# A change to a kernel

A Trainium2 kernel in raw Bass. Each change is traced through the code before it is run; then its result is given, and at the end why.

## The inputs

From the reference program:

~~~python
D_MODEL = 1024
BATCH = 1
SEQ = 512
DEPTH = 2
DEC_BATCH = 8
DEC_SEQ = 1
PAST_LEN = 256
PAGE_SIZE = 128
N_HEADS = 16
HEAD_DIM = D_MODEL // N_HEADS
N_KV = 4
HPG = N_HEADS // N_KV
N_BRANCH = 3
CMP_BLOCK = 32
CMP_HIDDEN = HEAD_DIM
SEL_BLOCK = 64
TOP_N = 16
WINDOW = 512
N_BUCKETS = 32
MAX_EXACT = N_BUCKETS // 2
MAX_DISTANCE = 1024
CONV_W = 3
D_FF = 256 * ((8 * D_MODEL // 3 + 255) // 256)
N_A = DEPTH // 2
N_B = DEPTH - N_A
Q_BLOCK = 32
EPS = 1e-6
kernel_name = 'yoco_shortconv_nsa_decoder_step'
_drawn_inputs = setup_inputs
def setup_inputs(seed: int = 0) -> dict:
    key = jax.random.key(seed)
    ks = iter(jax.random.split(key, 40))
    D = D_MODEL
    def nrm(shape, scale):
        return jax.random.normal(next(ks), shape, jnp.float32) * scale
    n_pages = PAST_LEN // PAGE_SIZE
    n_used = DEC_BATCH * n_pages
    n_pool = n_used + n_used // 4
    win_buf = min(WINDOW, PAST_LEN)
    return {
        'x_prompt': nrm((BATCH, SEQ, D), 1.0),
        'x_sample': nrm((DEC_BATCH, DEC_SEQ, D), 1.0),
        'c_prompt': nrm((BATCH, D), 1.0),
        'c_sample': nrm((DEC_BATCH, D), 1.0),
        'cache_kv': nrm((n_pool, PAGE_SIZE, 4, N_KV, HEAD_DIM), 1.0),
        'cache_win': nrm((DEC_BATCH, win_buf, 2, N_KV, HEAD_DIM), 1.0),
        'state_conv_a': nrm((N_A, DEC_BATCH, CONV_W - 1, D), 1.0),
        'state_ffn_conv': nrm((DEPTH, DEC_BATCH, CONV_W - 1, 2 * D_FF), 1.0),
        'page_table': jax.random.permutation(next(ks), n_pool)[:n_used].reshape(DEC_BATCH, n_pages).astype(jnp.int32),
        'mod_w': nrm((DEPTH, 2, D, 3 * D), 0.5 * D ** -0.5),
        'mod_b': nrm((DEPTH, 2, 3 * D), 0.01),
        'norm_g': 1.0 + nrm((DEPTH, 4, D), 0.05),
        'a_w_in': nrm((N_A, D, 3 * D), D ** -0.5),
        'a_conv_w': nrm((N_A, CONV_W, D), CONV_W ** -0.5),
        'a_conv_b': nrm((N_A, D), 0.01),
        'a_w_out': nrm((N_A, D, D), D ** -0.5),
        'kv_mod_w': nrm((D, 2 * D), 0.5 * D ** -0.5),
        'kv_mod_b': nrm((2 * D,), 0.01),
        'kv_norm_g': 1.0 + nrm((D,), 0.05),
        'w_kv': nrm((D, 6 * N_KV * HEAD_DIM), D ** -0.5),
        'cmp_pe': nrm((2, CMP_BLOCK, HEAD_DIM), 0.1),
        'cmp_w1': nrm((2, CMP_BLOCK * HEAD_DIM, CMP_HIDDEN), (CMP_BLOCK * HEAD_DIM) ** -0.5),
        'cmp_w2': nrm((2, CMP_HIDDEN, HEAD_DIM), CMP_HIDDEN ** -0.5),
        'b_w_qg': nrm((N_B, D, N_HEADS * HEAD_DIM + N_BRANCH * N_HEADS), D ** -0.5),
        'b_w_out': nrm((N_B, N_HEADS * HEAD_DIM, D), (N_HEADS * HEAD_DIM) ** -0.5),
        'rel_bias': nrm((N_BUCKETS, N_HEADS), 0.5),
        'ffn_w_up': nrm((DEPTH, D, 2 * D_FF), D ** -0.5),
        'ffn_conv_w': nrm((DEPTH, CONV_W, 2 * D_FF), CONV_W ** -0.5),
        'ffn_conv_b': nrm((DEPTH, 2 * D_FF), 0.01),
        'ffn_w_down': nrm((DEPTH, D_FF, D), D_FF ** -0.5),
    }
def setup_inputs(seed=0):
    import zlib
    import numpy as np
    out = dict(_drawn_inputs(seed))
    spreads = {}
    factors = {'a_conv_b': 8.0, 'kv_mod_b': 4.819, 'ffn_conv_b': 8.0}
    for name, (base, spread) in spreads.items():
        noise = np.random.default_rng([zlib.crc32(name.encode()), seed]).standard_normal(out[name].shape)
        drawn = base * np.exp(spread * noise) if base else spread * noise
        out[name] = jnp.asarray(drawn.astype(out[name].dtype))
    for name, factor in factors.items():
        out[name] = (out[name] * factor).astype(out[name].dtype)
    return out
~~~

## The kernel

This version passes the check below. Parts that the changes do not touch are left out, as marked.

~~~python
import math
from contextlib import ExitStack
import numpy as np
import concourse.bass as bass
from concourse import mybir
D = 1024
NP = 512
NS = 8
NT = NP + NS
HALF = NT // 2
KT = D // 128
FF = 2816
# ... lines 13 to 75 left out
def decoder_step(nc, A, O):
# ... lines 77 to 83 left out
    with ctx:
        base = (nc.sbuf_base + 63) // 64 * 64
        at = [base]
        def place(name, shape, dt=f32, offset=None):
            n = int(np.prod(shape[1:])) * 4
            if offset is None:
# ... lines 90 to 97 left out
        h_hi, h_at = place("h_hi", (128, KT, NT), f32r)
        h_lo = keep("h_lo", 128, KT, NT, dt=f32r)
# ... lines 100 to 270 left out
        def site(k):
            b0 = 24 * k
            return modT[:, b0:b0 + 8, :], modT[:, b0 + 8:b0 + 16, :], modT[:, b0 + 16:b0 + 24, :] if k < 4 else None
        def turns(e, count, body, first=False):
# ... lines 275 to 304 left out
        names = """passed consts_in tables_in x_in tr_done tr_taken_a tr_taken_v ones_set tab_set prep_done
# ... lines 306 to 308 left out
            t_ready hf_ready hhi_ready hlo_ready x_updated dve_seq
            z_made mixed mix_hi mix_lo z10_kept ub_zero
            conv_done silu_done af_ready act_hi_done act_lo_done up10_kept
            s_tr s_taken s_out
            pe_in cmpw_in pages_in0 pages_in1 pages_in2 pages_in3 pages_in4 pages_in5 pages_in6 pages_in7
            w1_zero page_tr page_rows rt_rest hid_done hid_act hid_lin hid_tanh cmp_done cmp_kept pe_tr line_in
# ... lines 315 to 321 left out
        S = {n: sem(n) for n in names}
# ... lines 323 to 332 left out
        def w_wait(e, phase, i, s):
            e.wait_ge(S[f"w_landed{s}"], W0[phase] + WI[phase] * (i + 1))
# ... lines 335 to 343 left out
        def _(sp):
# ... lines 345 to 387 left out
            def weights(phase, i, s, src, first=False):
                if not first:
                    hold(sp, S["w_lo_ready"], UBASE[phase] + 2 * i + s - 1)
                k = KOF[phase]
# ... lines 392 to 405 left out
            def out_w(phase, view):
                def body(i, first):
                    for s in range(2):
                        weights(phase, i, s, view[:, :, bass.ds(256 * i + 128 * s, 128)])
                turns(sp, 4, body)
            def up_w(phase, l, hh, between=None):
                def body(i, first):
                    for s in range(2):
                        weights(phase, i, s, w_up[l, :, :, bass.ds((hh * FH + i) * 128 + s * FF, 128)])
                body(0, True)
                if between is not None:
                    between()
                with sp.Fori(1, FH) as i:
                    body(i, False)
            def ffn_w(l, between):
                for hh in range(2):
                    up_w(f"up{l}{hh}", l, hh, between if hh == 0 else None)
# ... lines 423 to 449 left out
            for c, slot in enumerate(KV_SLOTS):
                if c == 1:
                    sp.wait_ge(S["unit_done"], UBASE["kv"])
                    sp.dma_start(line2[:, :], A["c_line"]).then_inc(S["line_in"], 16)
                    for q in range(14, 16):
                        mod_weights(q)
                for s in range(2):
                    weights("kv", c, s, w_kv[:, :, 256 * slot + 128 * s:256 * slot + 128 * s + 128])
            sp.wait_ge(S["hlo_ready"], 27)
# ... lines 459 to 547 left out
        def _(pe):
# ... lines 549 to 577 left out
            def norm_sum(m):
                for src, name, value in ((sq, "sq_added", 8 * m + 7), (sqt[1], "sq_ready", 8 * m + 8)):
                    pe.wait_ge(S[name], value)
                    for hh in range(2):
                        last = mm(pn[:, PSO + HALF * hh:PSO + HALF * (hh + 1)], ones[:, :], src[:, HALF * hh:HALF * (hh + 1)],
                                  start=(src is sq), stop=(src is not sq))
                        if src is not sq:
                            last.then_inc(S["norm_done" if hh else "sq_added"], 1)
            def norm_tiles(m, tiles):
                for k in tiles:
                    pe.wait_ge(S["sq_ready"], 8 * m + k + 1)
                    for hh in range(2):
                        last = mm(pn[:, PSO + HALF * hh:PSO + HALF * (hh + 1)], ones[:, :], o[:, k, HALF * hh:HALF * (hh + 1)],
                                  start=(k == 0), stop=(k == KT - 1))
                        if hh == 0:
                            last.then_inc(S["sq_added"], 1)
                        elif k == KT - 1:
                            last.then_inc(S["norm_done"], 1)
            def mod_product(q, tiles=range(KT)):
                where = MODS[q][2]
                use = sum(1 for m in MODS[:q] if m[2] == where)
                pe.wait_ge(S[f"mod_in_{where}"], 16 * (use + 1))
                if q >= 2:
                    pe.wait_ge(S["mod_row"], q - 1)
                for k in tiles:
                    j = k % 4
                    last = mm(mod_places(q)[0][32 * j:32 * j + 32, :], PT[:, R_C + k:R_C + k + 249:8], mw[where][:, k, :],
                              start=(k < 4), stop=(k >= 4))
                if tiles[-1] == KT - 1:
                    last.then_inc(S["mod_done"], 1)
            def mod_transpose(q):
                row, tr = mod_places(q)[1:]
                pe.wait_ge(S["mod_row"], q + 1)
                if q >= 2:
                    pe.wait_ge(S["mod_kept"], q - 1)
                for t in range(4):
                    last = mm(tr[:, NC9 * t:NC9 * t + NC9], row[:, 128 * t:128 * t + 128], sel9[:, :], start=True, stop=True)
                last.then_inc(S["mod_t"], 1)
            def mod_pair(q):
# ... lines 617 to 640 stand in the diff
                    slot = s
                    if not (isinstance(n, int) and n < 2):
                        pe.wait_ge(S["out_taken"], n - 1)
                else:
# ... lines 645 to 650 stand in the diff
                        for h in hs:
                            for c in range(2):
                                last = mm(pu[slot][:, PSO + HALF * c:PSO + HALF * (c + 1)], w[:, k, :],
                                          h[:, k, HALF * c:HALF * (c + 1)],
# ... lines 655 to 664 stand in the diff
            def ffn(l, q):
# ... lines 666 to 679 stand in the diff
            def kept_rows(p):
                pe.wait_ge(S["up10_kept"], 44 * (p + 1))
                for k in range(5):
                    bank = pm[0] if k < 4 else pm[1]
                    last = nc.tensor.transpose(bank[0:88, 128 * (k % 4):128 * (k % 4) + 128],
                                               up10[:, 2 * k:2 * k + 2, :].rearrange("p a b -> p (a b)"), ident[:, :])
                last.then_inc(S["s_tr"], 1)
            def mix_in(i, first):
                for u in range(6):
                    unit("mix_in", 3 * i + u // 2, u % 2, h_hi, h_lo, waits=[("hlo_ready", 2)] if first and u == 0 else ())
                    if first and u == 2:
                        mod_pair(4)
            turns(pe, 4, mix_in, first=True)
            phase("mix_out", act_hi, act_lo, waits=[("mix_lo", 1)])
            pe.wait_ge(S["out_taken"], UBASE["up00"])
            pe.wait_ge(S["z10_kept"], KT)
            nc.tensor.transpose(pm[0][0:80, 0:128], z10[:, :, :].rearrange("p a b -> p (a b)"), ident[:, :])\
                .then_inc(S["s_tr"], 1)
            mod_boundary(6, 1)
            ffn(0, 1)
            pe.wait_ge(S["out_taken"], UBASE["kv"])
# ... lines 701 to 716 stand in the diff
            tiles = [okv[:, m, :] for m in range(8)] + [kT[:, m, :] for m in range(4)]
            ordered = [tiles[2 * KV_SLOTS.index(sl) + g] for sl in range(6) for g in range(2)]
            for s3 in range(3):
                for i in range(4):
                    tr_group([ordered[4 * s3 + k][:, 128 * i:128 * i + 128] for k in range(4)])
            for s3 in range(3):
                t = group[0]
                pe.wait_ge(S["tr_taken_a" if t % 2 == 0 else "tr_taken_v"], (t - 4) // 2 + 1)
                for k in range(4):
                    last = nc.tensor.transpose(banks[t % 4][0:NS, 128 * k:128 * k + 128], ordered[4 * s3 + k][:, NP:NT],
                                               ident[:, :])
                last.then_inc(S["tr_done"], 1)
                group[0] += 1
            pe.wait_ge(S["tr_taken_a"], 15)
            pe.wait_ge(S["tr_taken_v"], 15)
            def cached_pages(c):
                for n in range(8 * c, 8 * c + 8):
                    pe.wait_ge(S[f"pages_in{n % 8}"], 32 * (c + 1))
                    if n >= 2:
                        pe.wait_ge(S["page_rows"], n - 1)
                    for gp in range(2):
# ... lines 738 to 741 left out
            def hidden(c):
# ... lines 743 to 749 left out
                for r in range(32):
                    if c == 1 and r == 16:
                        mod_pair(18)
# ... lines 753 to 756 left out
            mod_product(16)
            mod_product(17)
            pe.wait_ge(S["hid_act"], 1)
            mm(pnb[1][:, 0:160], w2b[:, 0, :], hx[:, :, :], start=True, stop=True).then_inc(S["cmp_done"], 1)
            mod_transpose(16)
            mod_transpose(17)
# ... lines 763 to 772 left out
            for k in range(KT):
                pe.wait_ge(S["hlo_ready"], 9 * 3 + 2 + k)
                for w, hs in ((wg_hi, (h_hi, h_lo)), (wg_lo, (h_hi,))):
                    for h in hs:
                        for c in range(2):
                            last = mm(pu[1][0:48, PSO + HALF * c:PSO + HALF * (c + 1)], w[:, k, :],
                                      h[:, k, HALF * c:HALF * (c + 1)], start=(k == 0 and w is wg_hi and h is h_hi),
                                      stop=(k == KT - 1 and w is wg_lo))
# ... lines 781 to 789 left out
            for P in range(PAIRS):
                if P == 1:
                    pe.wait_ge(S["g_kept"], 1)
                unit("q", P // 2, P % 2, h_hi, h_lo)
# ... lines 794 to 859 left out
            mod_pair(20)
# ... lines 861 to 935 left out
            phase("attn_out", h_hi, h_lo)
            pe.wait_ge(S["out_taken"], UBASE["up10"])
            mod_boundary(22, 5)
# ... lines 939 to 941 left out
            pe.wait_ge(S["s_taken"], 3)
            for n in range(10):
# ... lines 944 to 946 left out
                for k in range(4):
                    pe.wait_ge(S["x_updated"], 9 * 3 + 4 * kk + k + 2)
# ... lines 949 to 956 left out
        def _(act):
            fn = nc.scalar.activation
            banks = [pnb[0], pnb[1], pm[0], pm[1]]
            def split_hi(phase, i, s, first=False):
                w_wait(act, phase, i, s)
                if not first:
                    act.wait_ge(S["unit_done"], UBASE[phase] + 2 * i + s - 1)
                k = KOF[phase]
                fn(w_hi[s][:, 0:k, :], w_raw[s][:, 0:k, :], ACT.Copy).then_inc(S["w_hi_ready"], 1)
            def rows(first, last):
                for q in range(first, last):
                    out, row, _ = mod_places(q)
                    act.wait_ge(S["mod_done"], q + 1)
                    if q >= 2:
                        act.wait_ge(S["mod_t"], q - 1)
                    fn(row, out, ACT.Copy).then_inc(S["mod_row"], 1)
            def squares(m, waits, between={}):
                for k in range(KT):
                    for name, value in waits(k):
                        act.wait_ge(S[name], value)
                    fn(o[:, k, :], x[:, k, :], ACT.Square).then_inc(S["sq_ready"], 1)
                    if k in between:
                        rows(between[k], between[k] + 1)
# ... lines 980 to 982 left out
            def affine(q, scale, shift, gates=None):
                for k in range(KT + 1):
                    if k < KT:
                        act.wait_ge(S["t_ready"], 8 * q + k + 1)
                        if 8 * q + k >= 3:
                            act.wait_ge(S["hlo_ready"], 9 * ((8 * q + k - 3) // 8) + (8 * q + k - 3) % 8 + 2)
                        fn(hfs[k % 3][:, 0:NP], nt[k % 2][:, 0:NP], ACT.Identity, bias=shift[:, k, 0:1], scale=scale[:, k, 0:1])\
                            .then_inc(S["hf_ready"], 1)
                    if k > 0:
                        act.wait_ge(S["hf_ready"], 8 * q + k)
                        fn(h_hi[:, k - 1, 0:NP], hfs[(k - 1) % 3][:, 0:NP], ACT.Copy).then_inc(S["hhi_ready"], 1)
                    if gates is not None and k in (4, 7):
                        rows(gates + k // 7, gates + k // 7 + 1)
# ... lines 996 to 1013 left out
            squares(0, lambda k: [("prep_done", 1)] if k == 0 else [])
            rows(0, 2)
            root(0)
            rows(2, 4)
# ... lines 1018 to 1020 left out
            sh, s_, _ = site(0)
            affine(0, s_, sh)
            def mix_in(i, first, last_turn=False):
                for u in range(6):
# ... lines 1025 to 1030 left out
                    if first and u == 2:
                        rows(4, 6)
# ... lines 1033 to 1045 left out
            act.wait_ge(S["hlo_ready"], 9)
# ... lines 1047 to 1056 left out
            def out_phase(name, m, second=False):
                if m is not None:
                    fn(warm[:, :], epst[:, :], ACT.Sqrt)
                def body(i, first, last_turn=False):
                    for s in range(2):
# ... lines 1062 to 1068 left out
                        elif m is None and name in NEXT:
                            split_hi(NEXT[name], 0, s)
                        if m is not None:
# ... lines 1072 to 1075 left out
                    if last_turn and m is not None and name in NEXT:
# ... lines 1077 to 1105 left out
                    body(i, False)
                body(FH - 1, False, last_turn=True)
            def ffn(l, q):
                sh, s_, _ = site(2 * l + 1)
                affine(q, s_, sh, gates=MOD_AT[2 * l + 1] + 4)
                if l == 1:
                    act.wait_ge(S["ub_zero"], 2)
                up_phase(f"up{l}0", 2 * l)
                out_phase(f"down{l}0", None)
                up_phase(f"up{l}1", 2 * l + 1)
                out_phase(f"down{l}1", 4 * l + 3, second=True)
            def history_out(l):
                act.wait_ge(S["s_tr"], 2 + l)
                if l == 1:
                    act.wait_ge(S["s_out"], 16 * 5)
                fn(st[:, 0:4, :], pm[0][0:88, :].rearrange("p (a c) -> p a c", a=4), ACT.Copy)
                fn(st[:, 4, :], pm[1][0:88, 0:128], ACT.Copy).then_inc(S["s_taken"], 1)
                act.wait_ge(S["s_taken"], 2 + l)
                act.dma_start(O["new_ffn_conv_prompt"][l, 0].rearrange("j (t c) -> (j t) c", c=128), st[:, 0, :])\
                   .then_inc(S["s_out"], 16)
                for f in range(2):
                    dst = O["new_ffn_conv_sample"][l, :, 1, :].rearrange("(a f) (t c) -> f t a c", f=2, c=128)
# ... lines 1128 to 1138 stand in the diff
            act.dma_start(O["new_conv_a_sample"][0, :, 1, :].rearrange("b (t c) -> b t c", c=128), st_z[16:80, :])\
# ... lines 1140 to 1149 stand in the diff
                for s in range(2):
                    m = 2 * c + s
                    act.wait_ge(S["unit_done"], UBASE["kv"] + m + 1)
                    dst = okv[:, m, :] if m < 8 else kT[:, m - 8, :]
                    if m == 8:
                        act.wait_ge(S["hlo_ready"], 27)
                    fn(dst, prod[s], ACT.Copy).then_inc(S["out_taken"], 1)
                    if c < 5:
                        split_hi("kv", c + 1, s)
                    if m == 1:
                        act.wait_ge(S["cb_done"], 1)
                        for i in range(4):
                            last = fn(cb[:, i, :, :].rearrange("p e n -> p n e"),
                                      pm[0][:, 64 * i:64 * i + 256].rearrange("p (n e) -> p n e", e=16)[:, ::-1, :], ACT.Copy)
                        last.then_inc(S["cb_kept"], 1)
            for n in range(15):
                t = 15 + n
                if t % 2:
                    continue
                act.wait_ge(S["tr_done"], t + 1)
                if n < 12:
                    dst, src = kvt[:, n % 4, 512 * (n // 4):512 * (n // 4) + 512], banks[t % 4]
# ... lines 1172 to 1176 left out
            for c in range(2):
# ... lines 1178 to 1197 left out
                rows(16 + 2 * c, 18 + 2 * c)
# ... lines 1199 to 1208 left out
            sh, s_, _ = site(2)
# ... lines 1210 to 1265 left out
            rows(20, 22)
# ... lines 1267 to 1280 left out
            last.then_inc(S["s_exp"], 1)
            act.wait_ge(S["sP_tr"], 1)
            fn(pTn[0:8, 0:2, :], pm[1][0:8, 0:256].rearrange("p (k r) -> p k r", k=2), ACT.Copy).then_inc(S["sP_kept"], 1)
            fn(pTn[0:64, 2, :], pm[1][0:64, 256:384], ACT.Copy).then_inc(S["sP_kept"], 1)
            act.wait_ge(S["s_sc"], 2)
            for k in range(KT):
                act.wait_ge(S["c_added"], k + 1)
                fn(h_hi[:, k, 0:NP], qT[:, k, 0:NP], ACT.Copy).then_inc(S["oh_ready"], 1)
            split_hi("attn_out", 0, 0)
            split_hi("attn_out", 0, 1)
            act.wait_ge(S["sv_done"], NS + 1)
            fn(oR[:, :], pnb[0][:, 0:256], ACT.Copy).then_inc(S["oR_kept"], 1)
            act.wait_ge(S["oR_tr"], 1)
            for gp in range(2):
                for f in range(2):
                    e0 = 8 * gp + 4 * f
                    last = fn(oS[64 * f:64 * f + 64, 4 * gp:4 * gp + 4, :].rearrange("p q (bh bl) -> p q bh bl", bh=2),
                              pm[1][64 * f:64 * f + 64, 128 * gp:128 * gp + 128]
                              .rearrange("p (bl bh e) -> p e bh bl", bl=4, bh=2)[:, e0:e0 + 4], ACT.Copy)
            last.then_inc(S["oS_done"], 1)
            act.wait_ge(S["oS_done"], 1)
            fn(h_hi[:, :, NP:NT], oS[:, :, :], ACT.Copy).then_inc(S["oh_ready"], 1)
# ... lines 1303 to 1311 stand in the diff
            for n in range(10):
                act.wait_ge(S["y_tr"], n + 1)
                kk, i = divmod(n, 5)
                if i < 4:
                    fn(yt[:, i, 512 * kk:512 * kk + 512], banks[n % 4], ACT.Copy).then_inc(S["y_kept"], 1)
                else:
                    fn(yts[:, 512 * kk:512 * kk + 512], banks[n % 4][0:NS, :], ACT.Copy).then_inc(S["y_kept"], 1)
            act.wait_ge(S["win_out"], 16 * 11)
            act.wait_ge(S["kvp_out"], 16 * 4)
            act.wait_ge(S["s_out"], 16 * 8)
        @block.vector
        def _(dve):
            v = nc.vector
            banks = [pnb[0], pnb[1], pm[0], pm[1]]
            ch = Chain(dve, S["dve_seq"])
            def wide(ap, n):
                return ap.unsqueeze(2).to_broadcast([ap.shape[0], ap.shape[1], n])
            v.memset(PT[:, R_C + 72:R_XS], 0.0)
            v.memset(PT[:, R_XS + 64:PT_TILES * 128], 0.0)
            v.memset(epst[:, :], EPS)
            v.memset(ones[:, :], 1.0).then_inc(S["ones_set"], 1)
            v.memset(tab[32:33, :], 1.0).then_inc(S["tab_set"], 1)
# ... lines 1334 to 1361 left out
                ch.link(v.tensor_tensor(out, out, tmp, ALU.add))
            history(sca[:, :, :], PTv(R_STA, 128), PTv(R_ACW, 24), KT, ts[:, :, :])
            for l in range(2):
                history(scf[:, l], PTv(R_STF + 704 * l, 704), PTv(R_FCW + 132 * l, 132), 2 * FT,
                        nt[0][:, 0:352].rearrange("p (k b) -> p k b", b=NS))
            v.tensor_copy(st_z[0:1, 0:1], ones[0:1, 0:1]).then_inc(S["prep_done"], 1)
            def mods(first, last):
                for q in range(first, last):
                    dve.wait_ge(S["mod_t"], q + 1)
                    ft = 24 * MODS[q][0] + 4 * MODS[q][1]
                    v.tensor_tensor(modT[:, ft:ft + 4, :], mod_places(q)[2].rearrange("p (t r) -> p t r", t=4),
                                    wide(PT[:, ft:ft + 4], NC9), ALU.add).then_inc(S["mod_kept"], 1)
            def norm_scale(k, kept):
                s_ = site(k)[1]
                dve.wait_ge(S["mod_kept"], kept)
                ch.link(v.scalar_tensor_tensor(s_, s_, 1.0, wide(PTv(R_NG + 16 * k, 8) if k < 4 else PTv(R_KVG, 8), NC9),
                                               ALU.add, ALU.mult))
            def norm_gate(k, kept):
                gate = site(k)[2]
                dve.wait_ge(S["mod_kept"], kept)
                ch.link(v.tensor_tensor(gate, gate, wide(PTv(R_NG + 16 * k + 8, 8), NC9), ALU.mult))
            def mean(m, during=None):
# ... lines 1384 to 1390 stand in the diff
                for k in range(KT + 2):
                    if k < KT:
                        if 8 * q + k >= 2:
                            dve.wait_ge(S["hf_ready"], 8 * q + k - 1)
                        v.tensor_tensor(nt[k % 2][:, 0:NP], x[:, k, 0:NP], rstd[:, 0:NP], ALU.mult).then_inc(S["t_ready"], 1)
                    if k == 1:
                        ch.link(v.tensor_tensor(ts[:, :, :], x[:, :, NP:NT], rs_s, ALU.mult))
                        ch.link(v.tensor_tensor(ts[:, :, :], ts[:, :, :], scale[:, :, 1:NC9], ALU.mult))
                        ch.link(v.tensor_tensor(ts[:, :, :], ts[:, :, :], shift[:, :, 1:NC9], ALU.add))
                        ch.link(v.tensor_copy(h_hi[:, :, NP:NT], ts[:, :, :]))
                        v.tensor_tensor(h_lo[:, :, NP:NT], ts[:, :, :], h_hi[:, :, NP:NT].bitcast(f32), ALU.subtract)\
                            .then_inc(S["hlo_ready"], 1)
                    if k > 1:
                        dve.wait_ge(S["hhi_ready"], 8 * q + k - 1)
                        v.tensor_tensor(h_lo[:, k - 2, 0:NP], hfs[(k - 2) % 3][:, 0:NP], h_hi[:, k - 2, 0:NP].bitcast(f32),
                                        ALU.subtract).then_inc(S["hlo_ready"], 1)
            def update(p, gate, kept={}):
                ch.link(v.tensor_tensor(ts[:, :, :], o[:, :, NP:NT], rs_s, ALU.mult))
                ch.link(v.tensor_tensor(ts[:, :, :], ts[:, :, :], gate[:, :, 1:NC9], ALU.mult))
                v.tensor_tensor(x[:, :, NP:NT], x[:, :, NP:NT], ts[:, :, :], ALU.add).then_inc(S["x_updated"], 1)
                for k in range(KT):
                    ch.link(v.tensor_tensor(nt[k % 2][:, 0:NP], o[:, k, 0:NP], rstd[:, 0:NP], ALU.mult))
                    v.scalar_tensor_tensor(x[:, k, 0:NP], nt[k % 2][:, 0:NP], gate[:, k, 0:1], x[:, k, 0:NP], ALU.mult, ALU.add)\
                     .then_inc(S["x_updated"], 1)
                    if k in kept:
                        mods(kept[k], kept[k] + 1)
                dve.wait_ge(S["x_updated"], 9 * (p + 1))
# ... lines 1418 to 1435 left out
            mods(0, 2)
            mean(0)
            mods(2, 4)
# ... lines 1439 to 1441 left out
            sh, s_, _ = site(0)
            modulate(0, s_, sh)
            def mix(i, first):
                for e in range(2):
                    j = 2 * i + e
                    split_lo(6 * i + 3 * e + 2, e % 2, KT)
                    dve.wait_ge(S["out_taken"], 6 * i + 3 * e + 2)
                    if first and e == 0:
                        dve.wait_ge(S["ub_zero"], 1)
                    else:
                        dve.wait_ge(S["z10_kept"], j)
                    ch.link(v.tensor_tensor(ub[0][:, 2:2 + NT], sg[:, :], yb[0][:, :], ALU.mult))
                    v.tensor_copy(zflag[:, 0:1], ub[0][:, 2:3]).then_inc(S["z_made"], 1)
                    split_lo(6 * i + 3 * e + 3, (e + 1) % 2, KT)
                    w = [PT[:, bass.ds(R_ACW + 8 * t + j, 1)] for t in range(3)]
                    ch.link(conv(yb[1], ub[0], w, PT[:, bass.ds(R_ACB + j, 1)],
                                 sca[:, bass.ds(j, 1), :].rearrange("p o b -> p (o b)")))
                    dve.wait_ge(S["out_taken"], 6 * i + 3 * e + 3)
                    if first and e == 0:
                        dve.wait_ge(S["hlo_ready"], 9)
                        mods(4, 6)
                    else:
                        dve.wait_ge(S["mix_lo"], j)
                    v.tensor_tensor(hf[0][:, :], yb[1][:, :], af[:, :], ALU.mult).then_inc(S["mixed"], 1)
                    split_lo(6 * i + 3 * e + 4, e % 2, KT)
            ch.turns(4, 10, mix, first=True)
# ... lines 1468 to 1475 stand in the diff
                def body(i, first, last=False):
                    j = FH * half + i
                    for s in range(2):
                        n = UBASE[f"up{l}{half_l}"] + 2 * i + s
                        dve.wait_ge(S["out_taken"], n + 1)
                        if not (half == 0 and first):
                            dve.wait_ge(S["silu_done" if s else "af_ready"], j)
                        ft = FH * half_l + i + FT * s
                        w = [PT[:, bass.ds(R_FCW + 132 * l + 44 * t + ft, 1)] for t in range(3)]
                        conv(yb[s], ub[s], w, PT[:, bass.ds(R_FCB + 44 * l + ft, 1)],
                             scf[:, l, bass.ds(ft, 1), :].rearrange("p o b -> p (o b)")).then_inc(S["conv_done"], 1)
                        if first and half_l == 0 and s == 0:
                            dve.wait_ge(S["w_lo_ready"], UBASE[f"up{l}0"] + 2)
                        split_lo(n + 2, s, FH if last else KT)
                    if first and half_l == 0:
                        mods(gates, gates + 2)
                    dve.wait_ge(S["silu_done"], j + 1)
                    dve.wait_ge(S["conv_done"], 2 * j + 1)
                    if not (half == 0 and first):
                        dve.wait_ge(S["act_lo_done"], j)
                    v.tensor_tensor(af[:, :], sg[:, :], yb[0][:, :], ALU.mult).then_inc(S["af_ready"], 1)
                ch.turns(FH, 6, body, first=(half_l == 0), last=True)
            def add_halves(l):
                def body(i, first, last=False):
                    for s in range(2):
                        dve.wait_ge(S["unit_done"], UBASE[f"down{l}1"] + 2 * i + s + 1)
                        ok = o[:, bass.ds(2 * i + s, 1), :].rearrange("p a n -> p (a n)")
                        v.tensor_tensor(ok, ok, prod[s], ALU.add).then_inc(S["out_taken"], 1)
                        if not last:
                            split_lo(UBASE[f"down{l}1"] + 2 * i + 2 + s, s, FH)
                with dve.Fori(0, 3) as i:
                    body(i, False)
                body(3, False, True)
            def ffn(l, q):
                sh, s_, _ = site(2 * l + 1)
                modulate(q, s_, sh)
                ffn_pairs(l, 2 * l, 0)
                out_splits(f"down{l}0")
                ffn_pairs(l, 2 * l + 1, 1)
                add_halves(l)
# ... lines 1516 to 1523 stand in the diff
            dve.wait_ge(S["w_lo_ready"], UBASE["kv"] + 2)
            for c in range(1, 6):
                for s in range(2):
                    split_lo(UBASE["kv"] + 2 * c + s, s, KT)
            for n in range(15):
                t = 15 + n
                if t % 2 == 0:
                    continue
                dve.wait_ge(S["tr_done"], t + 1)
                if n < 12:
                    dst, src = kvt[:, n % 4, 512 * (n // 4):512 * (n // 4) + 512], banks[t % 4]
                else:
                    dst, src = kvs[:, 512 * (n - 12):512 * (n - 12) + 512], banks[t % 4][0:NS, :]
                v.tensor_copy(dst, src).then_inc(S["tr_taken_v"], 1)
            for c in range(2):
                if c == 1:
                    mods(18, 20)
                dve.wait_ge(S["hid_done"], c + 1)
                if c == 1:
                    dve.wait_ge(S["cmp_done"], 1)
                hid = pn[:, 0:162].rearrange("p (g n) -> p g n", g=2)
# ... lines 1545 to 1553 left out
                if c == 0:
                    mods(16, 18)
# ... lines 1556 to 1560 left out
            sh, s_, _ = site(2)
# ... lines 1562 to 1631 left out
            rows = sc[:, :, :, :].rearrange("p i e n -> p (i e) n")
            ch.link(v.tensor_reduce(cm[:, :], rows, AX.X, ALU.max))
            ch.link(v.tensor_scalar(cm[:, :], cm[:, :], FLOOR, None, ALU.max))
            v.tensor_tensor(rows, rows, wide(cm[:, :], 16), ALU.subtract).then_inc(S["c_max"], 1)
            sample_queries()
            mods(20, 22)
# ... lines 1638 to 1650 left out
            ch.link(v.tensor_reduce(cd[:, :], rows, AX.X, ALU.add))
# ... lines 1652 to 1659 left out
            v.tensor_tensor(rows, rows, wide(cd[:, :], 16), ALU.mult).then_inc(S["c_prob"], 1)
# ... lines 1661 to 1682 left out
            ch.link(v.reciprocal(scof[:, 0:3], sden[:, 0:3]))
            for br, gcol in ((0, 1), (1, 2), (2, 0)):
                ch.mark(v.tensor_tensor(scof[:, br:br + 1], scof[:, br:br + 1], gr[:, gcol:gcol + 1], ALU.mult))
            ch.settle()
            for br, c0, n in ((0, 0, 264), (1, 264, 264), (2, 528, 64)):
                last = v.tensor_scalar(Sa[:, c0:c0 + n], Sa[:, c0:c0 + n], scof[:, br:br + 1], None, ALU.mult)
            last.then_inc(S["s_p"], 1)
            add_compressed(range(3, 8))
            dve.wait_ge(S["sP_tr"], 1)
            dve.wait_ge(S["p_zero"], 1)
            for bh in range(2):
                last = v.tensor_copy(pTm[:, :, 4 * bh:4 * bh + 4, 16 * bh:16 * bh + 16],
                                     pm[0][:, :].rearrange("p (j bl bh e) -> p j bl bh e", j=4, bl=4, bh=2)[:, :, :, bh, :])
            last.then_inc(S["p_set"], 1)
            for k in range(KT):
                dve.wait_ge(S["oh_ready"], k + 1)
                v.tensor_tensor(h_lo[:, k, 0:NP], qT[:, k, 0:NP], h_hi[:, k, 0:NP].bitcast(f32), ALU.subtract)\
                    .then_inc(S["olo_ready"], 1)
            dve.wait_ge(S["oh_ready"], 9)
            dve.wait_ge(S["oS_done"], 1)
            v.tensor_tensor(h_lo[:, :, NP:NT], oS[:, :, :], h_hi[:, :, NP:NT].bitcast(f32), ALU.subtract)\
                .then_inc(S["olo_ready"], 1)
# ... lines 1705 to 1712 stand in the diff
            mean(7)
            update(3, site(3)[2])
        @block.gpsimd
        def _(pool):
            g = nc.gpsimd
            def split_lo(phase, i, s):
                n, k = UBASE[phase] + 2 * i + s, KOF[phase]
                pool.wait_ge(S["w_hi_ready"], n + 1)
                g.tensor_tensor(w_lo[s][:, 0:k, :], w_raw[s][:, 0:k, :], w_hi[s][:, 0:k, :].bitcast(f32), ALU.subtract)\
                    .then_inc(S["w_lo_ready"], 1)
            def add_square(m, k, s, first):
                pool.wait_ge(S["sq_ready"], 8 * m + k + 1)
                if first:
                    if m > 0:
                        pool.wait_ge(S["norm_done"], m)
                    g.tensor_copy(sq[:, :], sqt[s][:, :]).then_inc(S["sq_added"], 1)
                else:
                    pool.wait_ge(S["sq_added"], 8 * m + k)
                    g.tensor_tensor(sq[:, :], sq[:, :], sqt[s][:, :], ALU.add).then_inc(S["sq_added"], 1)
            pool.wait_ge(S["mod_done"], 4)
            for s in range(2):
# ... lines 1734 to 1781 left out
            def ffn(l, q):
                up_phase(f"up{l}0", 2 * l, 0)
                up_phase(f"up{l}1", 2 * l + 1, 1)
# ... lines 1785 to 1838 left out
~~~

## The check

Each version is built for the chip and then run in the instruction-level simulator with its race detector on. The run must end, and the outputs must be finite and agree with the reference within bounds. A version can fail by a data race, a semaphore race, a deadlock, NaN or inf, wrong values, a read of memory that it has not written, or a refusal by the build. The simulator fills memory that was never written with NaN and refuses most reads of bytes that still belong to an earlier tile.

## Change 1, to the kernel above

~~~diff
--- before.py
+++ after.py
@@ -617,24 +617,29 @@
                 for step in (mod_product, mod_transpose):
                     step(q)
                     step(q + 1)
-            def mod_boundary(q, m, extra=None):
+            def mod_boundary(q, m, extra=(lambda: None,) * 3):
                 mod_product(q, range(4))
                 norm_sum(m)
                 mod_product(q, range(4, KT))
                 mod_product(q + 1)
+                extra[0]()
                 mod_transpose(q)
                 mod_transpose(q + 1)
-                mod_pair(q + 2)
-                if extra is not None:
-                    extra()
-                norm_tiles(m + 1, range(KT))
+                mod_product(q + 2)
+                norm_tiles(m + 1, range(2))
+                mod_transpose(q + 2)
+                extra[1]()
+                norm_tiles(m + 1, range(2, KT))
+                mod_product(q + 3)
+                mod_transpose(q + 3)
+                extra[2]()
             pe.wait_ge(S["tr_taken_a"], 8)
             pe.wait_ge(S["tr_taken_v"], 7)
             mod_pair(0)
             pe.wait_ge(S["ones_set"], 1)
             norm_tiles(0, range(KT))
             mod_pair(2)
-            def unit(phase, i, s, hi, lo, slot=None, waits=()):
+            def unit(phase, i, s, hi, lo, slot=None, waits=(), between=None):
                 n = UBASE[phase] + 2 * i + s
                 pe.wait_ge(S["w_lo_ready"], n + 1)
                 if slot is None:
@@ -645,6 +650,8 @@
                     pe.wait_ge(S["out_taken"], n)
                 kk = KOF[phase]
                 for k in range(kk):
+                    if between is not None:
+                        between(k)
                     for name, value in waits:
                         pe.wait_ge(S[name], value + k)
                     for w, hs in ((w_hi[s], (hi, lo)), (w_lo[s], (hi,))):
@@ -655,10 +662,11 @@
                                           start=(k == 0 and w is w_hi[s] and h is hi),
                                           stop=(k == kk - 1 and w is w_lo[s]))
                 last.then_inc(S["unit_done"], 1)
-            def phase(name, hi, lo, waits=(), extra=None):
+            def phase(name, hi, lo, waits=(), extra=None, between=None):
                 def body(i, first):
                     for u in range(2):
-                        unit(name, i, u, hi, lo, waits=waits if first and u == 0 else ())
+                        unit(name, i, u, hi, lo, waits=waits if first and u == 0 else (),
+                             between=between if first and u == 0 else None)
                     if first and extra is not None:
                         extra()
                 turns(pe, dict(UNITS)[name] // 2, body, first=True)
@@ -666,14 +674,16 @@
                 gates = MOD_AT[2 * l + 1] + 4
                 pe.wait_ge(S["rs_ready"], 4 * l + 3)
                 pe.wait_ge(S["s_taken"], 1 + l)
-                mod_product(gates)
-                mod_product(gates + 1)
+                def gate_products(k):
+                    if k in (1, 4):
+                        mod_product(gates + k // 4)
                 def gate_transposes():
                     mod_transpose(gates)
                     mod_transpose(gates + 1)
                 for hh in range(2):
                     if hh == 0:
-                        phase(f"up{l}0", h_hi, h_lo, waits=[("hlo_ready", 9 * q + 2)], extra=gate_transposes)
+                        phase(f"up{l}0", h_hi, h_lo, waits=[("hlo_ready", 9 * q + 2)], extra=gate_transposes,
+                              between=gate_products)
                     else:
                         phase(f"up{l}1", h_hi, h_lo)
                     phase(f"down{l}{hh}", act_hi, act_lo, waits=[("act_lo_done", FH * (2 * l + hh) + 1)])
@@ -701,16 +711,16 @@
             def first_kept_rows():
                 pe.wait_ge(S["s_taken"], 1)
                 kept_rows(0)
-            mod_boundary(12, 3, extra=first_kept_rows)
             def block_bias(first, last):
+                if first == 0:
+                    pe.wait_ge(S["s_taken"], 2)
+                    pe.wait_ge(S["line_in"], 16)
                 for r in range(first, last):
                     x0 = 32 * (r - 15) + 481
                     prev = mm(pm[0][:, 16 * r:16 * r + 16], line2[:, x0:x0 + 128], tabp[:, :], start=True, stop=True)
                 if last == 28:
                     prev.then_inc(S["cb_done"], 1)
-            pe.wait_ge(S["s_taken"], 2)
-            pe.wait_ge(S["line_in"], 16)
-            block_bias(0, 28)
+            mod_boundary(12, 3, extra=(first_kept_rows, lambda: block_bias(0, 10), lambda: block_bias(10, 28)))
             phase("kv", h_hi, h_lo, waits=[("hlo_ready", 9 * 2 + 2)])
             pe.wait_ge(S["out_taken"], UBASE["q"])
             pe.wait_ge(S["cb_kept"], 1)
@@ -1128,11 +1138,12 @@
                     act.dma_start(dst[f], st[44 * f:44 * f + 44, 1:5, :]).then_inc(S["s_out"], 16)
             out_phase("mix_out", 1)
             root(1)
-            rows(6, 10)
-            squares(2, lambda k: [("x_updated", k + 2)])
+            rows(6, 8)
+            squares(2, lambda k: [("x_updated", k + 2)], between={0: 8})
             act.wait_ge(S["s_tr"], 1)
             fn(st_z[:, :], pm[0][0:80, 0:128], ACT.Copy).then_inc(S["s_taken"], 1)
             root(2)
+            rows(9, 10)
             act.wait_ge(S["s_taken"], 1)
             act.dma_start(O["new_conv_a_prompt"][0, 0].rearrange("j (t c) -> (j t) c", c=128), st_z[0:16, :])\
                .then_inc(S["s_out"], 16)
@@ -1140,10 +1151,11 @@
                .then_inc(S["s_out"], 16)
             ffn(0, 1)
             root(3)
-            rows(12, 16)
-            squares(4, lambda k: [("x_updated", 9 + k + 2)])
+            rows(12, 14)
+            history_out(0)
+            squares(4, lambda k: [("x_updated", 9 + k + 2)], between={0: 14})
             root(4)
-            history_out(0)
+            rows(15, 16)
             sh, s_, _ = site(4)
             affine(2, s_, sh)
             for c in range(6):
@@ -1303,9 +1315,10 @@
             act.wait_ge(S["olo_ready"], 9)
             out_phase("attn_out", 5)
             root(5)
-            rows(22, 26)
-            squares(6, lambda k: [("x_updated", 18 + k + 2)])
+            rows(22, 24)
+            squares(6, lambda k: [("x_updated", 18 + k + 2)], between={0: 24})
             root(6)
+            rows(25, 26)
             ffn(1, 4)
             root(7)
             history_out(1)
@@ -1384,7 +1397,7 @@
                 dve.wait_ge(S["rms_ready"], m + 1)
                 v.reciprocal(rstd[:, :], rstd[:, :]).then_inc(S["rs_ready"], 1)
                 if during is not None:
-                    mods(during, during + 2)
+                    mods(during, during + (2 if m % 2 else 1))
                 dve.wait_ge(S["rs_ready"], m + 1)
             rs_s = rstd[:, NP:NT].unsqueeze(1).to_broadcast([128, KT, NS])
             def modulate(q, scale, shift):
@@ -1468,8 +1481,8 @@
             out_splits("mix_out")
             norm_gate(0, 6)
             mean(1, during=6)
-            update(0, site(0)[2], kept={3: 8, 4: 9})
-            mean(2)
+            update(0, site(0)[2], kept={4: 8})
+            mean(2, during=9)
             norm_scale(1, 10)
             def ffn_pairs(l, half, half_l):
                 gates = MOD_AT[2 * l + 1] + 4
@@ -1516,8 +1529,8 @@
             ffn(0, 1)
             norm_gate(1, 12)
             mean(3, during=12)
-            update(1, site(1)[2], kept={3: 14, 4: 15})
-            mean(4)
+            update(1, site(1)[2], kept={4: 14})
+            mean(4, during=15)
             norm_scale(4, 16)
             sh, s_, _ = site(4)
             modulate(2, s_, sh)
@@ -1705,8 +1718,8 @@
             out_splits("attn_out")
             norm_gate(2, 22)
             mean(5, during=22)
-            update(2, site(2)[2], kept={3: 24, 4: 25})
-            mean(6)
+            update(2, site(2)[2], kept={4: 24})
+            mean(6, during=25)
             norm_scale(3, 26)
             ffn(1, 4)
             norm_gate(3, 28)
~~~

### Trace

1. Hunks in order.
 - `mod_boundary`: `extra` becomes a triple; the pair `q+2`, `q+3` is broken up around `norm_tiles(m+1, ...)`. It touches pn, the banks of `mod_places`, `mod_done`, `mod_t` and `sq_ready`.
 - `unit` and `phase`: a `between(k)` hook runs before each k of the first unit.
 - PE `ffn`: gate products move into that unit at k=1 and k=4.
 - `block_bias`: split 0..10 and 10..28, with its waits moved inside; it writes pm[0].
 - ACT: `rows` split three ways per boundary, and `history_out(0)` moved ahead of `squares(4)`.
 - DVE: `mods` split 2, 1 (at update k=4), 1 (inside the even `mean`).

2. DVE counts. `mods(during, during + (2 if m % 2 else 1))`: m=1,3,5 give 6-7, 12-13, 22-23; `kept={4: 8}`, 14, 24 follow; m=2,4,6 give 9, 15, 25. Means 0 and 7 show no `during`. Before `norm_scale(1, 10)` mod_kept is 10, before `norm_scale(4, 16)` it is 16, and before `norm_scale(3, 26)` it is 26. Each index occurs once, in order.

3. Can boundary q=6, m=1 lock? PE: product 6, norm_sum(1), product 7, then transposes 6 and 7, waiting for mod_row 7 and 8. ACT gives these by `rows(6, 8)` after root(1). Product 8 waits mod_row 7. `norm_tiles(2, range(2))` waits sq_ready 17 and 18.
 ACT: square 0, then `rows(8, 9)` waiting mod_done 9 and mod_t 7, both earlier on PE than the tiles; then square 1. Squares 0 and 1 need x_updated 2 and 3, given at update k=0 and 1, before DVE stops at k=4.
 PE transpose 8 waits mod_row 9 and mod_kept 7; `mods(6, 8)` in mean(1) has passed. That raises mod_t to 9, which DVE awaits at k=4. No cycle.

4. The tail of that boundary. After tile 7, product 9 waits mod_row 8, and transpose 9 waits mod_row 10 and mod_kept 8. ACT gives mod_row 10 by `rows(9, 10)` after root(2), which needs only the norm from PE. DVE in mean(2) waits mod_t 10 after writing the reciprocal; ACT's `rows` waits on nothing from that. The st_z copy waits s_tr 1, issued before the boundary. It ends. Boundaries 12 and 22 have the same arithmetic.

5. Gate products: does ACT's affine wait for PE while PE waits for affine? With l=0, gates=10. Affine at k=4 runs `rows(10, 11)`, waiting mod_done 11. PE does product 10 at `between(1)`, after unit k=0 used hlo_ready 11 (9+2). DVE makes tile 0's lo at its k=2 from ACT's hi tile 0 at ACT k=1. Satisfied before k=4.
 Product 11 at `between(4)` needs unit k=3, thus hi tile 3, made at ACT k=4 before `rows(10)`. It waits mod_row 10 only. ACT's `rows(11)` is at k=7. Closed.

6. The unit's other entry wait is `w_lo_ready`, n+1. Its `split_hi` must come before affine on ACT, or ACT would hang at `rows(10)`. The visible line `if last_turn and m is not None and name in NEXT:` fits a split in the out phase, and kv's splits beginning at c+1 shows the first kv split is made beforehand. The body of that branch is left out. SP issues `body(0, True)` before `between()`, so the first weights do not depend on the later mod loads.

7. Does a product inside an open accumulation in pu[0] clear its bits? The Trainium skill's PSUM page says a first matmul clears bits across its whole bank in the quadrants written. Before this change, rows(10) was read at affine k=4 while unit 0 could already be writing pu[0], without an order. Products of that index in pu[0] would have raced then, so they lie elsewhere. If they lie in pu[1], unit 1 follows hi tile 7, which ACT makes at k=8, after `rows(11)`.

8. Norm now stays open across transpose q+2 and `block_bias`. Is tr inside a bank of pn? Previously DVE's `mods(8)` and `mods(9)` at update k=3 and 4 read tr while PE ran norm_tiles for earlier k, unordered; a shared bank would have collided. So those trs avoid pn, and `block_bias` writes pm[0] only. The sum survives. Products q+2 and q+3 also keep off an open norm: q+2 is finished before tile 0, and q+3 starts after tile 7.

9. `kept_rows(0)` now runs in `extra[0]`, before transposes 12 and 13, writing pm[0] and pm[1][0:128]. Could tr or a product be there? For trs 14 and 15, the earlier `kept_rows` ran with DVE's reads still unordered, so pm is excluded. For products, z10's transpose sits in pm[0] across products 6 to 9, so a product of full bank width there would have destroyed it. pm[1] is not excluded by a printed line for products 12 and 13; `mod_places` is left out, so this stays an uncertainty rather than a finding.

10. `history_out(0)`. It waits s_tr 2, raised in `extra[0]` after products 12 and 13; of this boundary's products and transposes, ACT's `rows(12, 14)` needs exactly those. It then sets s_taken 2, and squares(4) follow. PE in `extra[1]` waits s_taken 2, which sq_ready 33 and 34 already follow on ACT. Then block 0..10 writes pm[0] after both history copies have completed. Is st shared with buffers the update uses? `history_out(1)` runs beside update(3), which uses nt, ts, o and x, so st is apart from those. Its s_out wait applies only to l=1 and stays 80 (2+3 DMAs).

11. `block_bias` again: r 0..9 covers columns 0..159, r 10..27 covers 160..447, each its own group with start and stop. `cb_done` rises once, when last is 28, and ACT reads only after it. `line_in` is raised by SP after unit_done reaches the kv base, ahead of `mod_weights(14)` on the same queue, so the earlier wait cannot block: product 14 precedes it on PE. tr 15 and product 15 fall between the two parts; tr 15 is off pm[0] by step 9's reasoning on trs, while for product 15 `mod_places` is left out, so that stays an uncertainty.

12. Weighing: every printed wait has an earlier increment, and counts agree. The riskiest new access is `kept_rows` writing pm[1] before rows 13 is read; the next is the gate product inside unit 0, closed by tile 0's `hlo_ready` and the k=8 order. No fault is established on the printed lines; a pass is the forecast, with the left-out bank map as the main doubt.

Verdict before the run: it passes the check (chance of passing: 77 in 100).

### Result

The version passed the check. It also gave the right result on a Trainium2 chip.

## Why change 1 passed

A near version deadlocked:

~~~text
DeadlockException: Deadlock detected!
simulate(): machine quiescent with 25 timeline(s) still parked — deadlock:
  core 0 I-11350: parked on SemWait { wait: SyncWait { sync_type: semaphore, id: 135, ant_name: Some("hhi_ready"), wait_mode: sem_ge_imm, wait_value: Some(16), wait_reg: None }, receive_overhead_ns: 7 }
  core 0 I-13463: parked on SemWait { wait: SyncWait { sync_type: semaphore, id: 127, ant_name: Some("out_taken"), wait_mode: sem_ge_imm, wait_value: Some(33), wait_reg: None }, receive_overhead_ns: 35 }
[cut]
~~~

From that version to this one:

~~~diff
--- before.py
+++ after.py
@@ -640,5 +640,5 @@
             norm_tiles(0, range(KT))
             mod_pair(2)
-            def unit(phase, i, s, hi, lo, slot=None, waits=()):
+            def unit(phase, i, s, hi, lo, slot=None, waits=(), between=None):
                 n = UBASE[phase] + 2 * i + s
                 pe.wait_ge(S["w_lo_ready"], n + 1)
@@ -651,4 +651,6 @@
                 kk = KOF[phase]
                 for k in range(kk):
+                    if between is not None:
+                        between(k)
                     for name, value in waits:
                         pe.wait_ge(S[name], value + k)
@@ -661,8 +663,9 @@
                                           stop=(k == kk - 1 and w is w_lo[s]))
                 last.then_inc(S["unit_done"], 1)
-            def phase(name, hi, lo, waits=(), extra=None):
+            def phase(name, hi, lo, waits=(), extra=None, between=None):
                 def body(i, first):
                     for u in range(2):
-                        unit(name, i, u, hi, lo, waits=waits if first and u == 0 else ())
+                        unit(name, i, u, hi, lo, waits=waits if first and u == 0 else (),
+                             between=between if first and u == 0 else None)
                     if first and extra is not None:
                         extra()
@@ -672,12 +675,14 @@
                 pe.wait_ge(S["rs_ready"], 4 * l + 3)
                 pe.wait_ge(S["s_taken"], 1 + l)
-                mod_product(gates)
+                def gate_products(k):
+                    if k in (1, 4):
+                        mod_product(gates + k // 4)
                 def gate_transposes():
-                    mod_product(gates + 1)
                     mod_transpose(gates)
                     mod_transpose(gates + 1)
                 for hh in range(2):
                     if hh == 0:
-                        phase(f"up{l}0", h_hi, h_lo, waits=[("hlo_ready", 9 * q + 2)], extra=gate_transposes)
+                        phase(f"up{l}0", h_hi, h_lo, waits=[("hlo_ready", 9 * q + 2)], extra=gate_transposes,
+                              between=gate_products)
                     else:
                         phase(f"up{l}1", h_hi, h_lo)
~~~

The riskiest place is the pair of gate products, because ACT stops for them inside the affine that feeds the same unit. `if gates is not None and k in (4, 7):` runs `rows(10, 11)` at k=4 and `rows(11, 12)` at k=7 (l=0, gates=10), waiting for `mod_done` 11 and 12. `if k in (1, 4):` issues product 10 after unit k=0 and product 11 after unit k=3. The first needs only tile 0 and the second only tiles 0 to 3; ACT writes hi tile 3 at its k=4, before `rows(10, 11)`. Both stops are fed.

The near version had `mod_product(gates + 1)` in `gate_transposes`, after both units. Unit 0 needs `hlo_ready` 11+7=18, the lo of tile 7, whose hi tile ACT writes at k=8, behind the stop at k=7 for `mod_done` 12. That closes a cycle of PE, DVE and ACT.

The message fits: `hhi_ready` 16 is 8*1+9-1, DVE's wait for hi tile 7 with q=1. `out_taken` 33 is one past 24+8=32 units, so it is likely a waiter on the first up unit; the message does not name its engine, and the ACT and PE entries are cut.

The rule is that queues run in order and a wait's increment must not lie behind that wait. It comes from the code, and the message agrees.

The trace in hindsight. The forecast was right. Step 5 decided it: the products at k=1 and k=4 need no tile made after the `rows` stops that wait for them.

Step 5 has one false phrase, "It waits `mod_row` 10 only": `mod_product` also has `pe.wait_ge(S[f"mod_in_{where}"], 16 * (use + 1))`. The conclusion stands, since the run ended.

Step 6 names `w_lo_ready` as the unit's other entry wait and passes over `pe.wait_ge(S["out_taken"], n - 1)`; the wait for `out_taken` at `UBASE["up00"]`, ahead of the boundary, already covers it for the first up unit.

Step 6 rested on a left-out branch of the out phase, and steps 7 to 9 inferred the banks of `mod_places`, which are not printed. The open doubt of step 9, `kept_rows` writing pm[1] before a row is read, is settled by the pass and by the chip's right result.

The trace did not test the neighbouring order, product 11 after the whole unit, which is the one that deadlocks.

To carry over. When a matmul that another engine waits for is moved into or behind a loop fed tile by tile by that engine, find the last tile issued before that engine's wait and check that the matmul needs no later one.
